# A change to a kernel

A Trainium2 kernel in Tile. Each change is traced through the code before it is run; then its result is given, and at the end why.

## The inputs

From the reference program:

~~~python
D_MODEL = 1024
BATCH = 1
SEQ = 1024
DEPTH = 2
GRID_W = 64
CTX_LEN = 256
N_MOD = 6
EPS = 1e-6
ROPE_THETA = 10000.0
BLOCK = 128
CONV_DIM = 512
MLA_HEADS = 8
MLA_Q_LORA = 256
MLA_KV_LORA = 128
MLA_NOPE = 64
MLA_ROPE = 32
MLA_V = 64
SWA_HEADS = 16
SWA_KV_HEADS = 4
SWA_HEAD_DIM = 64
WINDOW = 128
N_EXPERTS = 16
EC_CAPACITY = 2
D_FF_EXPERT = 1024
AB_SPLITS = [CONV_DIM, 2 * CONV_DIM, 3 * CONV_DIM, 3 * CONV_DIM + MLA_Q_LORA, 3 * CONV_DIM + MLA_Q_LORA + MLA_KV_LORA]
AB_IN = 3 * CONV_DIM + MLA_Q_LORA + MLA_KV_LORA + MLA_ROPE
AB_OUT = CONV_DIM + MLA_HEADS * MLA_V
SWA_QKV = (SWA_HEADS + 2 * SWA_KV_HEADS) * SWA_HEAD_DIM
N_EVEN = (DEPTH + 1) // 2
N_ODD = DEPTH // 2
kernel_name = "hybrid_dit_conv_mla_swa_ecmoe"
_drawn_inputs = setup_inputs
def setup_inputs(seed: int = 0) -> dict:
    key = jax.random.key(seed)
    ks = jax.random.split(key, 32)
    nrm = jax.random.normal
    D, F, E = D_MODEL, D_FF_EXPERT, N_EXPERTS
    f32 = jnp.float32
    return {
        "x": nrm(ks[0], (BATCH, SEQ, D), f32),
        "c": nrm(ks[1], (BATCH, D), f32),
        "ctx": nrm(ks[2], (BATCH, CTX_LEN, D), f32),
        "c_ctx": nrm(ks[3], (D,), f32),
        "mod_w": nrm(ks[4], (DEPTH, D, N_MOD * D), f32) * (0.5 * D ** -0.5),
        "mod_b": nrm(ks[5], (DEPTH, N_MOD * D), f32) * 0.01,
        "norm1_g": 1.0 + 0.01 * nrm(ks[6], (DEPTH, D), f32),
        "norm2_g": 1.0 + 0.01 * nrm(ks[7], (DEPTH, D), f32),
        "ab_w_in": nrm(ks[8], (N_EVEN, D, AB_IN), f32) * D ** -0.5,
        "conv_w": nrm(ks[9], (N_EVEN, 3, CONV_DIM), f32) * 3 ** -0.5,
        "conv_b": nrm(ks[10], (N_EVEN, CONV_DIM), f32) * 0.01,
        "mla_q_norm_g": 1.0 + 0.01 * nrm(ks[11], (N_EVEN, MLA_Q_LORA), f32),
        "mla_w_uq": nrm(ks[12], (N_EVEN, MLA_Q_LORA, MLA_HEADS * (MLA_NOPE + MLA_ROPE)), f32) * MLA_Q_LORA ** -0.5,
        "mla_kv_norm_g": 1.0 + 0.01 * nrm(ks[13], (N_EVEN, MLA_KV_LORA), f32),
        "mla_w_ukv": nrm(ks[14], (N_EVEN, MLA_KV_LORA, MLA_HEADS * (MLA_NOPE + MLA_V)), f32) * MLA_KV_LORA ** -0.5,
        "ab_w_out": nrm(ks[15], (N_EVEN, AB_OUT, D), f32) * AB_OUT ** -0.5,
        "swa_w_qkv": nrm(ks[16], (N_ODD, D, SWA_QKV), f32) * D ** -0.5,
        "swa_sink": nrm(ks[17], (N_ODD, SWA_HEADS), f32) * 0.5,
        "swa_w_out": nrm(ks[18], (N_ODD, SWA_HEADS * SWA_HEAD_DIM, D), f32) * (SWA_HEADS * SWA_HEAD_DIM) ** -0.5,
        "router_w": nrm(ks[19], (DEPTH, D, E), f32) * D ** -0.5,
        "exp_w_gate": nrm(ks[20], (DEPTH, E, D, F), f32) * D ** -0.5,
        "exp_w_up": nrm(ks[21], (DEPTH, E, D, F), f32) * D ** -0.5,
        "exp_w_down": nrm(ks[22], (DEPTH, E, F, D), f32) * F ** -0.5,
        "final_g": 1.0 + 0.01 * nrm(ks[23], (D,), f32),
    }
def setup_inputs(seed=0):
    import zlib
    import numpy as np
    out = dict(_drawn_inputs(seed))
    spreads = {}
    factors = {'ctx': 8.452,
     'mod_b': 4.027,
     'norm1_g': 22.716,
     'norm2_g': 64.0,
     'conv_b': 200.0,
     'mla_q_norm_g': 200.0,
     'mla_w_uq': 10.469,
     'mla_kv_norm_g': 200.0,
     'swa_sink': 8.0,
     'final_g': 200.0,
     'c_ctx': 3.152,
     'mla_w_ukv': 3.641,
     'swa_w_qkv': 2.741,
     'swa_w_out': 2.749}
    for name, (base, spread) in spreads.items():
        noise = np.random.default_rng([zlib.crc32(name.encode()), seed]).standard_normal(out[name].shape)
        drawn = base * np.exp(spread * noise) if base else spread * noise
        out[name] = __import__('jax').numpy.asarray(drawn.astype(out[name].dtype))
    for name, factor in factors.items():
        out[name] = (out[name] * factor).astype(out[name].dtype)
    return out
~~~

## The kernel

This version passes the check below. Parts that the changes do not touch are left out, as marked.

~~~python
import numpy as np
from functools import partial
from contextlib import ExitStack, contextmanager
import concourse.bass as bass
from concourse import mybir
from concourse._compat import with_exitstack
from concourse.masks import make_identity
F32 = mybir.dt.float32
QUEUES = {mybir.EngineType.PE, mybir.EngineType.Activation, mybir.EngineType.DVE, mybir.EngineType.Pool, mybir.EngineType.SP}
F32R = mybir.dt.float32r
BF16 = mybir.dt.bfloat16
I32 = mybir.dt.int32
# ... lines 13 to 15 left out
AX = mybir.AxisListType
PSUM = bass.MemoryType.PSUM
DRAM = bass.MemoryType.DRAM
D = 1024
NX = 1024
NC = 256
NT = NX + NC
TC = NC // 128
TX = NX // 128
# ... lines 25 to 32 stand in the diff
SWA_ORDER = [
    ("vh2", 2), ("lo0", 1), ("Q", 0), ("AV1", 2), ("mx2", 1), ("S3", 1), ("Qh", 0), ("vl2", 2),
    ("mu", 3), ("V0", 1), ("e2", 1), ("mx3", 1), ("T1", 1), ("vh0", 1), ("S0", 0), ("AV2", 2),
    ("vl0", 1), ("hi1", 1), ("ee", 2), ("T2", 1), ("e3", 1), ("hi2", 1), ("mx0", 0), ("AV3", 2),
    ("e0", 0), ("lo1", 1), ("AV4", 2), ("lo2", 1), ("S1", 0), ("se", 1), ("T3", 1), ("T0", 0),
    ("ob", 2), ("sum", 2), ("N", 2), ("hi3", 1), ("hi0", 0), ("ot", 2), ("mx1", 0), ("lo3", 1),
# ... lines 39 to 80 left out
def hybrid_block_kernel(ctx, tc, A, out, dbg=None, upto=99):
    nc = tc.nc
    dbg = dbg or {}
    pe, act, dve, pool, sp = nc.tensor, nc.scalar, nc.vector, nc.gpsimd, nc.sync
    def sbuf(name, side=None):
        return tc.tile_pool(name=name, bufs=1, side=side, reuse_waits="tile")
    const = ctx.enter_context(sbuf("const"))
# ... lines 88 to 98 left out
    def bank(tag, name):
        bufs, banks = cur["tags"][tag]
        return cur["p"].tile([128, 512 * banks], F32, tag=tag, bufs=bufs, name=name)
    ident = const.tile([128, 128], F32, name="ident")
    make_identity(nc, ident)
    ones = const.tile([128, 1], F32, name="ones")
    dve.memset(ones, 1.0)
    identr = const.tile([128, 128], F32R, name="identr")
# ... lines 107 to 112 stand in the diff
        act.activation(warm, src, f, scale=0.0)
    rp = ctx.enter_context(sbuf("route"))
    router = {}
# ... lines 116 to 127 left out
    def hilo(hi, lo, src):
        act.copy(hi, src)
# ... lines 130 to 134 left out
    def rstd_steps(pool_, ss, n, dim, tag, out=None):
        v = pool_.tile([128, max(n, 4)], F32, tag=tag + "v", bufs=2, name="v")[:, :n]
        t = pool_.tile([128, max(n, 4)], F32, tag=tag + "t", bufs=2, name="t")[:, :n]
        y = pool_.tile([128, max(n, 4)], F32, tag=tag + "y", bufs=6, name="y")[:, :n]
        dve.tensor_scalar(v, ss, dim * EPS, None, op0=ALU.add)
        yield
        dve.tensor_scalar(y.bitcast(I32), v.bitcast(I32), -0.5, 1597463007.0, op0=ALU.mult, op1=ALU.add)
        yield
        c = 1.0
        for _ in range(3):
# ... lines 145 to 183 left out
    class Ring:
        def __init__(self, raws):
            self.raws, self.turn = list(raws), 0
# ... lines 187 to 191 left out
        def tile(self, shape, dtype=F32):
            p, bufs = self.raws[self.turn]
            self.turn = (self.turn + 1) % len(self.raws)
            return p.tile(shape, dtype, tag="raw", bufs=bufs, name="raw")
    class Ahead:
        def __init__(self):
            self.st = ExitStack()
            self.pool = self.st.enter_context(sbuf("pre0"))
            self.close = self.st.close
            self.yT = self.pool.tile([128, 8, 128], F32, name="yT0")
# ... lines 202 to 204 left out
        def load(self):
            self.raw = [self.read(ring.tile([128, 2, D]), c) for c in range(3)]
            self.first = [ring.tile([128, 2, D], F32R) for _ in range(2)]
            pool.tensor_copy(self.first[0], self.raw[0])
            pool.tensor_sub(self.first[1], self.raw[0], self.first[0].bitcast(F32))
# ... lines 210 to 217 left out
    class Part:
        def __init__(self, cs, l, part, pool_):
            self.cs, self.l, self.part, self.pool = cs, l, part, pool_
            self.w = {}
        def load(self, k):
            self.w[k] = ring.tile([128, 2048])
            sp.dma_start(self.w[k], A["mod_w"][self.l, k * 128:(k + 1) * 128, self.part * 2048:(self.part + 1) * 2048])
# ... lines 225 to 229 left out
        def use(self, k):
# ... lines 231 to 236 left out
        def sum(self):
            dve.tensor_add(self.mb, self.pm, self.mb)
        def store(self):
            for s in range(2):
# ... lines 241 to 248 stand in the diff
            if k == 4:
                self.mb = self.pool.tile([128, 512], F32, tag="modbr", bufs=1, name="modb")
# ... lines 251 to 263 stand in the diff
                        dve.scalar_tensor_tensor(a, w[:, i], cv, a, op0=ALU.mult, op1=ALU.add)
                    else:
                        dve.tensor_scalar(a, w[:, i], cv, None, op0=ALU.mult)
        def sum(self):
            n = 64 * len(self.ss)
            pm, mb = bank(self.tag, "pm"), self.mb
            for j in range(2 * len(self.ss)):
                pe.matmul(pm[32 * j:32 * j + 32, :], ones.to_broadcast([128, 32]),
                          self.acc[j // 2][:, j % 2 * 512:j % 2 * 512 + 512], start=True, stop=True)
            dve.tensor_add(mb[:n], pm[:n, :], mb[:n])
            for s in self.ss:
# ... lines 275 to 281 stand in the diff
        n = 0
        for load in loads[:ahead]:
            load()
        for load, use in todo:
            yield
            use()
            if load:
                n += 1
                for more in loads[n + ahead - 1:n + ahead]:
                    more()
# ... lines 292 to 298 stand in the diff
            p = bank("B", "ptr")
            for j in range(min(4, n - b)):
                pe.transpose(p[:, j * 128:(j + 1) * 128], src[:, (b + j) * 128:(b + j + 1) * 128], ident)
            outs.append(p)
        return outs
    def layer0_conv(hp, wp, cp):
        hT = [[hp.tile([128, 8, 256], F32R, name=f"hT{g}_{i}") for i in range(2)] for g in range(5)]
# ... lines 306 to 310 left out
        dve.tensor_copy(cs, csil.rearrange("p (k s) -> p k s", s=2).unsqueeze(3).to_broadcast([128, 8, 2, 16]))
        cols = hp.tile([128, 2, 2, 8], F32, name="cols0")
        ngc = hp.tile([128, 8], F32, name="ngc")
        class Group:
            def __init__(self, g):
                self.g, self.s, self.p, self.diag, self.r = g, 1 if g == 0 else 0, {}, True, None
            def load(self):
                self.x = ring.tile([128, 2, D])
                sp.dma_start(self.x, A["xin"][self.g * 256:(self.g + 1) * 256, :].rearrange("(t p) n -> p t n", p=128))
            def sq(self, i):
                if not i:
                    self.ss = cp.tile([128, 2], F32, tag="ssx", bufs=2, name="ssx")
                junk = cp.tile([128, D], F32, tag="junk", bufs=1, name="junk")
                act.activation(junk, self.x[:, i], AF.Square, accum_out=self.ss[:, i:i + 1])
            def norm(self):
                r = yield from rstd_steps(cp, self.ss, 2, D, "rx")
# ... lines 327 to 364 left out
        class Chunk:
            def __init__(self, c0, n):
                self.c0, self.n, self.raw, self.wh, self.wl = c0, n, [], [], []
            def load(self, i):
                raw = ring.tile([128, 4, self.n])
                sp.dma_start(raw, A["w_in"][i * 512:(i + 1) * 512, self.c0:self.c0 + self.n].rearrange("(k p) c -> p k c", p=128))
                self.raw += [raw[:, :2], raw[:, 2:]]
# ... lines 372 to 430 left out
        while between:
# ... lines 432 to 437 left out
        rest = modulations([Row(0, r, ss, cp, ring.tile, "C") for r, ss in ROWS], 2)
        calls = [0]
        for j in range(4):
            w = chunks[j]
            if j == 1:
                table(AF.Exp)
# ... lines 444 to 448 left out
            def proj(f, g):
                p = bank("A", "pc")[:, :256]
                for k in range(8):
                    mm3(p, w.wh[k][:, f * 128:(f + 1) * 128], w.wl[k][:, f * 128:(f + 1) * 128],
# ... lines 453 to 459 stand in the diff
                yy = y[:, yo:yo + n]
                dve.tensor_scalar(yy, z[:, zo - 1:zo - 1 + n], cw[:, j, 0:1], None, op0=ALU.mult)
                dve.scalar_tensor_tensor(yy, z[:, zo:zo + n], cw[:, j, 1:2], yy, op0=ALU.mult, op1=ALU.add)
                dve.scalar_tensor_tensor(yy, z[:, zo + 1:zo + 1 + n], cw[:, j, 2:3], yy, op0=ALU.mult, op1=ALU.add)
            def gate(g, p):
                sl = slice(g * 256, (g + 1) * 256)
                dve.scalar_tensor_tensor(y[:, sl], y[:, sl], cw[:, j, 3:4], p, op0=ALU.add, op1=ALU.mult)
            for g in range(5):
# ... lines 468 to 485 left out
                act.copy(gcs[:, sl], proj(1, g))
# ... lines 487 to 513 left out
    def latents(lp, hT, w, rest, kvT, kT, latT):
# ... lines 515 to 520 left out
        class Latent:
            def __init__(self, g):
                self.g = g
                self.ss = lp.tile([128, 4], F32, tag="ssl", bufs=2, name="ssl")
                self.p, self.q, self.lat = {}, {}, {}
# ... lines 526 to 592 left out
    def layer0_mixer():
# ... lines 594 to 596 left out
        with sbuf("l0h") as hp, sbuf("l0w") as wp:
            with sbuf("l0c") as cp, sbuf("rawx", side="right") as rx:
                ring.more([(rx, 3)] * 3)
                hT, chunk, rest = layer0_conv(hp, wp, cp)
# ... lines 601 to 611 left out
        with sbuf("l0a") as ap_, sbuf("l0t") as tp:
# ... lines 613 to 616 left out
            class Head:
                ops = {}
                def K(self, h, j, tag):
# ... lines 620 to 624 left out
                    if j in (0, 2, 4):
                        c0 = j * 256
# ... lines 627 to 727 left out
            with sbuf("l0b") as bp, psum("l0s", S=(2, 2), M=(1, 1), T=(2, 1), O=(1, 1)):
                class Pair:
                    def __init__(self, h, g):
                        self.h, self.g = h, g
                        self.mxm = bp.tile([128, 2], F32, tag="mx", bufs=4, name="mx")
                        self.sm = [bp.tile([128, 3], F32, tag="sm", bufs=8, name="sm") for _ in range(2)]
                        self.P, self.Sb, self.last, self.PT = {}, {}, {}, None
# ... lines 735 to 746 left out
                    def S(self, u, c):
                        if c == "a":
                            self.Sb[u] = bank("S", "psc")
                        c0 = 0 if c == "a" else 512
# ... lines 751 to 759 left out
                    def eM(self, u):
                        act.activation(self.probabilities(u)[:, NT - 256:], self.Mb[:, u * 256:u * 256 + 256], AF.Exp,
                                       bias=self.sm[u][:, 2:3], accum_out=self.sm[u][:, 0:1])
                    def e(self, u):
                        act.activation(self.probabilities(u)[:, :1024], self.Sb[u], AF.Exp,
                                       bias=self.sm[u][:, 2:3], accum_out=self.sm[u][:, 1:2])
                    def sum(self, u):
# ... lines 767 to 808 left out
                class Few(Pair):
                    def __init__(self, h):
                        self.h, self.g = h, 0
                        self.mxm, self.sms = [bp.tile([128, 2], F32, tag=t, bufs=2, name=t) for t in ("fmx", "fsm")]
                        self.P = bp.tile([128, 2, NC], F32, tag="fP", bufs=1, name="fP")
                        self.PT = [bp.tile([128, TC, 256], F32R, tag=f"fpt{i}", bufs=1, name=f"fpt{i}") for i in range(2)]
# ... lines 815 to 823 left out
                    def sum(self):
# ... lines 825 to 843 left out
                for step in range(steps_):
# ... lines 845 to 849 left out
                    for name, late in MLA_ORDER:
# ... lines 851 to 853 left out
                        stem, _, i = name.partition("@")
# ... lines 855 to 868 left out
    class Weights:
        def __init__(self, l, ring, split):
            self.ring, self.split = ring, split
            self.more, self.less, self.tile = ring.more, ring.less, ring.tile
            self.raw, self.ready = [], []
            self.todo = []
            for e in range(E):
                for n in range(2):
                    for c in range(2):
                        for w in ("exp_w_gate", "exp_w_up"):
                            self.todo.append(A[w][l, e, c * 512:(c + 1) * 512, n * 512:(n + 1) * 512])
                for c in range(4):
                    cs = slice(c * 256, (c + 1) * 256)
                    w = A["exp_w_down"][l, e]
                    self.todo.append(w[cs, :] if e < E - 1 else w[:, cs])
        def load(self, n=1):
            for src in self.todo[:n]:
                raw = self.tile([128, src.shape[0] // 128, src.shape[1]])
                sp.dma_start(raw, src.rearrange("(k p) f -> p k f", p=128))
                self.raw.append(raw)
            del self.todo[:n]
# ... lines 890 to 897 left out
        def convert(self, n, eng=None):
            for _ in range(n):
                self.ready.append(self.parts(self.raw.pop(0), eng))
        def get(self, eng=None):
            if not self.ready:
                if not self.raw:
                    self.load()
                self.convert(1, eng)
            return self.ready.pop(0)
    class OutWeights:
        def __init__(self, name, w_dram, bufs):
            self.st = ExitStack()
            self.pool = self.st.enter_context(sbuf(name))
            self.y_st = ExitStack()
            self.yp = self.y_st.enter_context(sbuf("owy"))
            self.y = None
            self.w_dram, self.bufs, self.raw = w_dram, bufs, []
            self.close = self.st.close
        def load(self, n):
            for c in range(len(self.raw), n):
                raw = self.pool.tile([128, 2, D], F32, tag="raw", bufs=self.bufs, name="raw")
                sp.dma_start(raw, self.w_dram[c * 256:(c + 1) * 256, :].rearrange("(k p) f -> p k f", p=128))
                self.raw.append(raw)
        def parts(self, c, W):
            self.load(c + 1)
# ... lines 923 to 928 left out
    class Out:
        def __init__(self, l, w_out, res_x, res_c, h2x_, acc_x_, W, wp, yp):
            self.yp = yp
            self.l, self.w_out, self.W, self.wp = l, w_out, W, wp
            self.src = lambda t: res_c(t) if t < TC else res_x(t - TC)
            self.acc = lambda t: (acc_c.rearrange("(t j) n -> t (j n)", j=4)[t * 128:(t + 1) * 128, :] if t < TC
                                  else acc_x_[(t - TC) * 128:(t - TC + 1) * 128, :])
# ... lines 936 to 941 stand in the diff
            self.wl.append(l_)
        def gate(self, s):
            g1 = self.wp.tile([128, D], F32, tag="g1", bufs=2 - self.l, name="g1")
            sp.dma_start(g1, mod_row(self.l, s, 2).partition_broadcast(128))
            self.mods[s] = [g1]
        def scale_load(self, s):
            self.ng = self.wp.tile([128, D], F32, tag="h2", bufs=2, name="ng2")
            load_bcast(self.ng, A["norm2_g"], self.l * D, D)
            for i, n in ((4, "A2"), (3, "B2")):
                r = self.wp.tile([128, D], F32, tag=n, name=n)
                sp.dma_start(r, mod_row(self.l, s, i).partition_broadcast(128))
                self.mods[s].append(r)
        def scale(self, s):
            A2 = self.mods[s][1]
            dve.scalar_tensor_tensor(A2, A2, 1.0, self.ng, op0=ALU.add, op1=ALU.mult)
    class OutTile:
        def __init__(self, o, t):
            self.o, self.wp, self.t, self.s, self.pp, self.pt = o, o.wp, t, 1 if t < TC else 0, {}, {}
            self.i = t if t < TC else t - TC
# ... lines 961 to 970 left out
        def hi(self):
            act.copy(self.yh, self.yT)
# ... lines 973 to 985 left out
        def xn(self, n):
            if n == 0:
                self.x = self.wp.tile([128, D], F32, tag="xn", bufs=2, name="xn")
                self.ss = self.wp.tile([128, 2], F32, tag="ss", bufs=2, name="ss")
            ns = slice(n * 512, (n + 1) * 512)
            dve.tensor_tensor(self.x[:, ns], self.pp[n], self.o.mods[self.s][0][:, ns], op=ALU.mult)
# ... lines 992 to 994 left out
        def sq(self, n):
            act.activation(self.pp[n], self.x[:, n * 512:(n + 1) * 512], AF.Square, accum_out=self.ss[:, n:n + 1])
        def norm(self):
            ss = self.wp.tile([128, 1], F32, tag="nss", bufs=2, name="nss")
            dve.tensor_add(ss, self.ss[:, 0:1], self.ss[:, 1:2])
            rstd(self.wp, ss, 1, D, "n", self.o.rr[self.s][:, self.i:self.i + 1])
        def mul(self):
            self.h = self.wp.tile([128, D], F32, tag="h2", bufs=2, name="h2")
            dve.scalar_tensor_tensor(self.h, self.x, self.o.rr[self.s][:, self.i:self.i + 1], self.o.mods[self.s][1],
                                     op0=ALU.mult, op1=ALU.mult)
        def add(self):
            dve.tensor_add(self.h, self.h, self.o.mods[self.s][2])
        def mul_add(self):
            self.h = self.wp.tile([128, D], F32, tag="h2", bufs=2, name="h2")
            act.activation(self.h, self.x, AF.Copy, scale=self.o.rr[self.s][:, self.i:self.i + 1])
            for i, op in ((1, ALU.mult), (2, ALU.add)):
                pool.tensor_tensor(self.h, self.h, self.o.mods[self.s][i], op=op)
        def store(self):
            sp.dma_start(self.o.h2(self.t), self.h)
        def T(self, b):
            self.pt[b] = bank("B", "pxT")
            for j in range(4):
                pe.transpose(self.pt[b][:, j * 128:(j + 1) * 128], self.x[:, (b * 4 + j) * 128:(b * 4 + j + 1) * 128], ident)
        def copy(self, b):
            if b == 0:
# ... lines 1020 to 1031 stand in the diff
            o = Out(l, w_out, res_x, res_c, h2x_, acc_x_, W, wp, [w_out.yp, ys.enter_context(sbuf("owy2"))] if l else [wp])
            tiles = [OutTile(o, t) for t in list(range(TC, TT)) + ([0, 1] if l == 0 else [])]
            o.first = tiles[0]
            def run(g):
                for _ in g:
                    pass
            def take(g, n):
                for _ in range(n):
                    next(g, None)
            if l:
                tiles[0].yh, tiles[0].yl = w_out.y
                tiles[0].load_x()
                o.gate(0)
                tiles[1].load_y()
            else:
                tiles[0].load_y(w_out.yT)
                w_out.last(W)
                tiles[1].load_y()
                tiles[0].load_x()
                o.gate(0)
            o.scale_load(0)
            tk = wp.tile([128, 418], F32, name="tk")
            sp.dma_start(tk, A["route"])
            o.weights(0)
            if l == 0:
                tiles[0].hi()
# ... lines 1058 to 1068 stand in the diff
                    tiles[j + 2].load_y()
                if y:
# ... lines 1071 to 1073 left out
                if z:
                    z.load_x()
                    if z.s not in o.mods:
                        o.gate(z.s)
                m0, m1 = x.M(0, range(8)), x.M(1, range(8))
                if j == 0:
                    z.hi()
                    z.lo()
                    for ks in ([0], [1], [2, 3], [4, 5], [6, 7]):
                        yield from x.M(0, ks)
                        yield from x.M(1, ks)
                    x.xn(0)
                    x.sq(0)
# ... lines 1087 to 1097 stand in the diff
                y.copy(1)
                for _ in range(5):
                    next(m0)
# ... lines 1101 to 1104 left out
                    z.hi()
                if not y.s:
# ... lines 1107 to 1112 stand in the diff
                for _ in range(9):
                    next(m1)
                    yield
                x.T(0)
# ... lines 1117 to 1124 stand in the diff
                    if x.s:
                        o.scale_load(1)
                yield from m1
            def last(y):
# ... lines 1129 to 1131 left out
                y.T(1)
                if not y.s:
# ... lines 1134 to 1139 stand in the diff
                    y.store()
            for j in range(8):
                run(steps(j))
                W.load(W.first.get(j, 0))
                if j == 6:
# ... lines 1145 to 1152 stand in the diff
            else:
                ys.close()
                w_out.y_st.close()
                W.further(3)
                rest = last(tiles[7])
# ... lines 1158 to 1175 stand in the diff
                o.scale(1)
                for y in tiles[8:]:
# ... lines 1178 to 1189 stand in the diff
                pool.dma_start(dbg["xm0"][:NC], acc_c.rearrange("(t j) n -> t (j n)", j=4))
            pool.dma_start(dbg[f"xm{l}"][NC:], acc_x_)
    def load_routers(tag, l, ss, scratch):
        rw = scratch[:, 0].rearrange("p (k e) -> p k e", e=E)
        sp.dma_start(rw, A["router_w"][l].rearrange("(k p) e -> p k e", p=128))
        cs = [(s, scratch[:, 1 + 2 * i, :24].rearrange("p (r k) -> p r k", k=8), scratch[:, 2 + 2 * i]) for i, s in enumerate(ss)]
# ... lines 1196 to 1200 left out
        for s, c, sh in cs:
            dve.scalar_tensor_tensor(c[:, 0], c[:, 0], 1.0, c[:, 1], op0=ALU.add, op1=ALU.mult)
            ra = rp.tile([128, 8, E], F32, tag="rA", bufs=2, name="rA")
            dve.tensor_tensor(ra, rw, c[:, 0].unsqueeze(2).to_broadcast([128, 8, E]), op=ALU.mult)
            dve.tensor_tensor(sh.rearrange("p (k e) -> p k e", e=E), rw, c[:, 2].unsqueeze(2).to_broadcast([128, 8, E]), op=ALU.mult)
            router[l, s] = [ra]
        yield
        for s, c, sh in cs:
            pb = bank(tag, "prb")
            pe.matmul(pb[:, :128], ones.to_broadcast([128, 128]), sh, start=True, stop=True)
# ... lines 1211 to 1237 stand in the diff
        p = bank("B", "paf")
        for j in range(TC):
            pe.transpose(p[:E, j * 128:(j + 1) * 128], aff[:, j, :], ident)
        act.copy(work[0], p[:E, :NC])
# ... lines 1242 to 1252 left out
        p = bank("B", "pidx")
        gi = rp.tile([128, E], I32, tag="cgi", name="cgi")
        gv = rp.tile([128, E], F32, tag="cgv", name="cgv")
        gg = rp.tile([128, 4], I32, tag="cgg", name="cgg")
        for j in range(4):
            js = slice(32 * j, 32 * j + 32)
            pe.matmul(p[js, :E], idf, ident[:E, :E], start=True, stop=True)
            pe.matmul(p[js, E:2 * E], val, ident[:E, :E], start=True, stop=True)
        for j in range(4):
            js = slice(32 * j, 32 * j + 32)
            dve.tensor_scalar(gi[js, :], p[js, :E], 4.0, float(j), op0=ALU.mult, op1=ALU.add)
# ... lines 1264 to 1271 stand in the diff
        pe.transpose(p[:, :128], aff.rearrange("p t e -> p (t e)"), ident)
        work = [wp.tile([128, 128], F32, tag="rwork", bufs=2, name="work") for _ in range(2)]
        act.copy(work[0], p[:, :128])
        val = wp.tile([128, 128], F32, name="rval")
        ids = wp.tile([128, 128], U32, name="rids")
        for r in range(16):
# ... lines 1278 to 1281 left out
            if r < 15:
                dve.match_replace(w2, val[:, rs8], w, -1.0)
# ... lines 1284 to 1290 stand in the diff
        (act if l else sp).dma_start(lists[l].rearrange("(p i) c -> p i c", p=128), pair)
        def backwards(a):
            return bass.AP(tensor=a.tensor, offset=a.offset + 127, ap=[list(a.ap[0]), [-1, 128]])
        m, n = val, 128
        while n > 16:
            n //= 2
            b = wp.tile([max(n, 32), 128], F32, tag="rb", bufs=2, name="rb")
# ... lines 1298 to 1319 left out
        dve.tensor_reduce(tau, c, axis=AX.X, op=ALU.min)
# ... lines 1321 to 1328 left out
        dve.reduce_sum(tc_, tm, axis=AX.X)
        yield
        cm = wp.tile([128, 128], F32, tag="rb", bufs=2, name="rcm")
# ... lines 1332 to 1346 left out
        ind = wp.tile([128, 112], F32, tag="rb", bufs=2, name="rind")
# ... lines 1348 to 1361 left out
        routed[0] = look_up
# ... lines 1363 to 1371 left out
    class Last:
        def __init__(self, idf, pick, y):
            self.idf, self.pick, (self.yh, self.yl) = idf, pick, y
# ... lines 1375 to 1397 left out
    def moe(l, h2x_, acc_x_, routed, W, gates2, extra, last, early=None, then=None, finish=None, lent=None):
        gi, gv, xgs = {}, {}, {}
        XG, XH, HH, YO = CFG[l]
        with sbuf("moe") as mp, psum("mop", A=(4, 1), B=(2, 1), C=(2, 1)):
# ... lines 1402 to 1432 left out
            mods = modulations([Row(1, r, ss, lent, W.tile, "B") for r, ss in ROWS_NEXT], 1) if l == 0 else iter(())
            with tc.manual_schedule(engines=QUEUES):
# ... lines 1435 to 1440 left out
                xT = prep(0)
                if l == 0:
                    W.convert(1)
                    cgi, cgv, cgg = route_ctx(mp, routed[1])
            for e in range(E):
                look_up(e + 5)
                gather(e + 2)
                xh, xl = xT
# ... lines 1449 to 1452 left out
                for n in range(2):
                    pg, pu = bank("A", "pg"), bank("A", "pu")
                    pcg = bank("C", "pcg")[:, :256] if l == 0 else None
                    for c in range(2):
                        gr, gh, gl = W.get()
                        ur, uh, ul = W.get()
                        for j in range(4):
# ... lines 1460 to 1463 left out
                            pe.matmul(pu, xh[:, k], uh[:, j], start=False, stop=False)
                            pe.matmul(pg, xl[:, k], gh[:, j], start=False, stop=k == 7)
# ... lines 1466 to 1472 stand in the diff
                        if e == n == 0 and late:
                            cT = prep_ctx(0)
                        while late:
# ... lines 1476 to 1488 left out
                    if l == 0:
                        csl = mp.tile([64, 256], F32, tag="csl", bufs=1, name="csl")
                        cuc = mp.tile([64, 256], F32, tag="cuc", bufs=1, name="cuc")
                        act.copy(cuc, pcg[64:128, :])
                        act.activation(csl, pcg[:64, :], AF.Silu)
                        dve.tensor_tensor(csl, csl, cuc, op=ALU.mult)
                        p = bank("B", "pct")
                        for j in range(2):
                            pe.transpose(p[:, j * 64:(j + 1) * 64], csl[:, j * 128:(j + 1) * 128], ident[:64, :64])
                        act.copy(chT[:, n * 4:n * 4 + 4, :].rearrange("p (c j) t -> p j c t", j=2),
# ... lines 1499 to 1501 left out
                if e + 1 < E:
                    xT = prep(e + 1)
                    if l == 0 and (e + 1) % 4 == 0:
                        cT = prep_ctx(e + 1)
                if l == 0 and e == E - 1:
                    table(AF.Exp, sil[:, 0:1])
                if e:
                    steps(mods, 1)
                wd = [W.get(pool if e == E - 1 and c % 2 else None) for c in range(4)]
                if e == E - 1:
                    last = last()
                    last.choose(gi[e], mp.tile([128, NX], F32, tag="xg", bufs=XG, name="tokens"))
                    break
                pd = [bank("C", "pd") for _ in range(2)]
# ... lines 1516 to 1534 left out
                pool.indirect_dma_start(out=acc_x_, out_offset=bass.IndirectOffsetOnAxis(ap=gi[e], axis=0),
                                        in_=yo, in_offset=None, compute_op=ALU.add)
# ... lines 1537 to 1568 left out
    def layer1_mixer(st1, last, load_qkv, w_qkv, cols, x_first):
        with sbuf("l1w") as wp, psum("l1p", A=(4, 1), B=(2, 1), C=(2, 1)):
# ... lines 1571 to 1580 left out
            class Tile:
                def __init__(self, t):
                    self.t, self.s, self.pp = t, 1 if t < TC else 0, {}
                    self.rows = slice((t - TC) * 128, (t - TC + 1) * 128)
                def load(self):
                    t = self.t
                    if t in x_first:
                        self.xt = x_first[t]
                    else:
                        self.xt = wp.tile([128, D], F32, tag="xt", bufs=3, name="xt")
                    if self.s:
                        pool.dma_start(self.xt, acc_c.rearrange("(t j) n -> t (j n)", j=4)[t * 128:(t + 1) * 128, :])
                    else:
                        if t not in x_first:
                            pool.dma_start(self.xt, acc_x[self.rows, :])
# ... lines 1596 to 1602 left out
                def add(self):
# ... lines 1604 to 1610 left out
                def sq(self):
                    self.xr = wp.tile([128, D], F32, tag="xr", bufs=2, name="xr")
                    self.ss = wp.tile([128, 1], F32, tag="ss", bufs=3, name="ss")
# ... lines 1614 to 1621 left out
                def parts(self):
                    for b in range(2):
                        bs = slice(b * 4, b * 4 + 4)
                        h = wp.tile([128, 4, 128], F32, tag="h", bufs=2, name="h")
                        for k in range(4):
                            act.activation(h[:, k], self.pt[b][:, k * 128:(k + 1) * 128], AF.Identity,
                                           scale=cols[:, 2 + self.s, b * 4 + k:b * 4 + k + 1],
                                           bias=cols[:, self.s, b * 4 + k:b * 4 + k + 1])
# ... lines 1630 to 1669 left out
            tiles = [Tile(t) for t in (2, 3, 4, 5, 6, 7, 8, 0, 9, 1)]
# ... lines 1671 to 1777 left out
                def __init__(self, i, kv):
                    self.i, self.kv = i, kv
                    lo_b, hi_b = max(0, i - 1), min(TX - 1, i + 1)
                    self.nl = (hi_b - lo_b + 1) * 128
                    self.nk = NC + self.nl
                    self.l0 = NC + lo_b * 128
                    self.blocks = [0, 1] + [TC + b for b in range(lo_b, hi_b + 1)]
                    self.nb = len(self.blocks)
                    self.nm, self.sm, self.se_ = [ap_.tile([128, 4], F32, tag=t, bufs=4, name=t) for t in ("nm", "sm", "se")]
                    self.Sb, self.P, self.last, self.PT = {}, {}, {}, None
# ... lines 1788 to 1906 left out
    with ExitStack() as st:
        split = st.enter_context(sbuf("split0", side="right"))
        W = Weights(0, ring, split)
        W.first = {1: 1, 2: 1, 3: 1}
        gates2, routed = [], {}
        W.gates = lambda: gates2.extend(load_gates2(0, split))
# ... lines 1913 to 1919 left out
            def tile(self, shape, dtype, tag, **_):
                return lp.tile(shape, dtype, tag={"modacc0": "lyh", "modacc1": "lyl", "modbr": "pick"}[tag], bufs=1, name=tag)
# ... lines 1922 to 1934 left out
            steps(load_routers("B", 1, (0,), scratch), 9)
# ... lines 1936 to 1947 left out
        moe(0, h2x, acc_x, routed, W, gates2, EX[0], last, early, ahead, lent=Lent())
# ... lines 1949 to 1953 left out
    with ExitStack() as st:
        ring = st.enter_context(sbuf("ring1", side="right"))
        W = Weights(1, Ring([(ring, 4)] * 4 + [(pre.pool, 4)] * 4), ring)
        W.first = {j: 2 for j in range(1, 5)}
# ... lines 1958 to 1961 left out
        W.further = further
        gates2, routed = [], {}
        W.gates = lambda: gates2.extend(load_gates2(1, ring))
# ... lines 1965 to 1971 left out
                ss = fp.tile([128, TX, 2], F32, name="ss")
# ... lines 1973 to 1980 left out
                    dve.tensor_tensor(x, last.spread(t, 0, "A"), x, op=ALU.add)
                def quarter(c, j):
                    v = xs[j][:, :, c * 256:(c + 1) * 256]
                    dve.tensor_tensor(v, last.quarter(c, j, "A").rearrange("p (t n) -> p t n", t=2), v, op=ALU.add)
# ... lines 1985 to 2088 left out
    arrays, A = {}, {}
    for name, a in _layout({k: np.asarray(v) for k, v in inputs.items()}).items():
        arrays[f"in_{name}_dram"] = a
        A[name] = nc.dram_tensor(f"in_{name}_dram", a.shape, mybir.dt.from_np(a.dtype), kind="ExternalInput").ap()
# ... lines 2093 to 2097 left out
~~~

## The check

Each version is built for the chip and then run in the instruction-level simulator with its race detector on. The run must end, and the outputs must be finite and agree with the reference within bounds. A version can fail by a data race, a semaphore race, a deadlock, NaN or inf, wrong values, a read of memory that it has not written, or a refusal by the build. The simulator fills memory that was never written with NaN and refuses most reads of bytes that still belong to an earlier tile. Tile gives a tile its slot at its first write; tiles of one tag take their slots in the order in which the code first writes them, while other ready work may be reordered; a deadlock over slots is found when the kernel is built. The race detector takes semaphore waits and drains, with what follows from them, as order. Queue order serves between TensorE's matmuls and transposes, except in the row-tile case below; on another engine it does not order a compute instruction's write after an earlier compute instruction's read, whatever the distance. It also counts as data races, when nothing orders them, two engines on one PSUM bank and 32-partition quadrant, reads included; two matmuls from different row tiles of one tiling mode into one bank and quadrant; and two Pool instructions in which different Q7 cores both read or both write the same 16 partitions, the cores being counted from each operand's start partition. A wait on an engine's compute instruction covers its earlier compute instructions. Most reads of SBUF or PSUM bytes last written under another tensor's name are refused, padding included.

## Change 1, to the kernel above

~~~diff
--- before.py
+++ after.py
@@ -25,8 +25,7 @@
 TT = NT // 128
 CFG = [(2, 2, 4, 1), (2, 1, 2, 1)]
 EX = (2, 1)
-ROWS = [(3, (0, 1)), (4, (0, 1)), (2, (0, 1))]
-ROWS_OUT = [(5, (0, 1))]
+ROWS = [(3, (0, 1)), (4, (0, 1)), (2, (0, 1)), (5, (0, 1))]
 ROWS_NEXT = [(0, (0, 1)), (1, (0, 1)), (3, (0,)), (4, (0,)), (2, (0,)), (5, (0,))]
 E = 16
 EPS = 1e-6
@@ -107,6 +106,8 @@
     act.copy(identr, ident)
     identb = const.tile([128, 128], BF16, name="identb")
     act.copy(identb, ident)
+    fold = const.tile([128, E], F32, name="fold")
+    dve.reduce_sum(fold, ident.rearrange("p (q e) -> p e q", q=4)[:, :E], axis=AX.X)
     csil = const.tile([128, 16], F32, name="csil")
     warm = const.tile([128, 1], F32, name="warm")
     def table(f, src=ones):
@@ -241,8 +242,7 @@
                 pool.dma_start(modr[self.l, s, self.part * 2048:(self.part + 1) * 2048].rearrange("(j n) -> j n", j=4),
                                self.mb[16 * s::32, :])
     class Row:
-        def __init__(self, l, r, ss, pool_, tile, tag, n=2):
-            self.n = n
+        def __init__(self, l, r, ss, pool_, tile, tag):
             self.l, self.r, self.ss, self.pool, self.tile, self.tag = l, r, ss, pool_, tile, tag
             self.w = {}
         def load(self, k):
@@ -251,13 +251,13 @@
                 for j in range(2 * len(self.ss)):
                     sp.dma_start(self.mb[32 * j:32 * j + 32, :],
                                  _ap(A["mod_b"], (self.l * 6 + self.r) * D + j % 2 * 512, [[0, 32], [1, 512]]))
-            w = self.w[k] = self.tile([128, self.n, D])
-            sp.dma_start(w, A["mod_w"][self.l, k * 128:(k + self.n) * 128, self.r * D:(self.r + 1) * D].rearrange("(k p) n -> p k n", p=128))
+            w = self.w[k] = self.tile([128, 2, D])
+            sp.dma_start(w, A["mod_w"][self.l, k * 128:(k + 2) * 128, self.r * D:(self.r + 1) * D].rearrange("(k p) n -> p k n", p=128))
         def use(self, k):
             if not k:
                 self.acc = [self.pool.tile([128, D], F32, tag=f"modacc{s}", bufs=1, name="modacc") for s in self.ss]
             w = self.w.pop(k)
-            for i in range(self.n):
+            for i in range(2):
                 for s, a in zip(self.ss, self.acc):
                     cv = csil[:, 2 * (k + i) + s:2 * (k + i) + s + 1]
                     if k + i:
@@ -275,7 +275,7 @@
                 pool.dma_start(modr[self.l, s, self.r * D:(self.r + 1) * D].rearrange("(j n) -> j n", j=2),
                                mb[64 * s:64 * s + 64:32, :])
         def units(self):
-            return [(partial(self.load, k), partial(self.use, k)) for k in range(0, 8, self.n)] + [(None, self.sum)]
+            return [(partial(self.load, k), partial(self.use, k)) for k in range(0, 8, 2)] + [(None, self.sum)]
     def modulations(rows, ahead):
         todo = [u for x in rows for u in x.units()]
         loads = [load for load, _ in todo if load]
@@ -292,7 +292,6 @@
     def steps(gen, n):
         for _ in range(n):
             next(gen, None)
-    steps_of = steps
     def transposes8(src, n=8):
         outs = []
         for b in range(0, n, 4):
@@ -453,7 +452,7 @@
                         hT[g][0][:, k, :], hT[g][1][:, k, :], k == 0, k == 7)
                 if j or g > 1:
                     calls[0] += 1
-                    if calls[0] % 7 in (1, 4):
+                    if calls[0] % 5 in (1, 3):
                         next(rest, None)
                 return p
             def taps(zo, yo, n):
@@ -936,6 +935,12 @@
             self.h2 = lambda t: (h2c[t * 128:(t + 1) * 128, :] if t < TC else h2x_[(t - TC) * 128:(t - TC + 1) * 128, :])
             self.wh, self.wl, self.mods, self.lg = [], [], {}, {}
             self.rr = {s: rp.tile([128, TX], F32, tag="rr", bufs=2, name="rr") for s in range(2)}
+            self.aff = {s: p.tile([128, n, E], F32, tag=f"raff{s}", name="raff") for s, n, p in ((0, TX, wp), (1, TC, rp))[:2 - l]}
+            self.router = {}
+            for s in self.aff:
+                r = self.router[s] = wp.tile([128, 8, 32], F32, tag=("rpair", "rP1")[s], name="rP")
+                dve.memset(r[:, :, E:], 0.0)
+                dve.tensor_copy(r[:, :, :E], router[l, s][0])
         def weights(self, c):
             h_, l_ = self.w_out.parts(c, self.W)
             self.wh.append(h_)
@@ -1020,12 +1025,27 @@
                 self.xT = self.wp.tile([128, 8, 128], F32, tag="xT", bufs=1, name="xT")
             act.copy(self.xT[:, b * 4:b * 4 + 4, :], self.pt[b].rearrange("p (k t) -> p k t", t=128))
         def R(self):
+            p = bank("B", "plT")
+            for k in range(8):
+                q = k % 4 * 32
+                pe.matmul(p[q:q + 32, :128], self.o.router[self.s][:, k], self.xT[:, k], start=k < 4, stop=k >= 4)
+            self.lT = self.wp.tile([128, 128], F32, tag="rb", bufs=2, name="lT")
+            act.copy(self.lT, p[:, :128])
+        def F(self):
             lg = self.o.lg
             if self.s not in lg:
                 lg[self.s] = bank("C", "lg")
-            c0 = self.i * E
-            for k in range(8):
-                pe.matmul(lg[self.s][:, c0:c0 + E], self.xT[:, k], router[self.o.l, self.s][0][:, k], start=k == 0, stop=k == 7)
+            self.lg = lg[self.s][:, self.i * E:(self.i + 1) * E]
+            pe.matmul(self.lg, self.lT, fold, start=True, stop=True)
+        def soft(self):
+            a = self.o.aff[self.s][:, self.i, :]
+            m, d = [self.wp.tile([128, 1], F32, tag=t, bufs=2, name=t) for t in ("rm", "rd")]
+            dve.scalar_tensor_tensor(a, self.lg, self.o.rr[self.s][:, self.i:self.i + 1], router[self.o.l, self.s][1],
+                                     op0=ALU.mult, op1=ALU.add)
+            dve.tensor_reduce(m, a, axis=AX.X, op=ALU.max, negate=True)
+            act.activation(a, a, AF.Exp, bias=m, accum_out=d)
+            dve.reciprocal(d, d)
+            dve.tensor_scalar(a, a, d, None, op0=ALU.mult)
     def mixer_out(l, w_out, res_x, res_c, h2x_, acc_x_, routed, W):
         with sbuf("ow", side="right" if l else None) as wp, psum("owp", A=(4, 1), B=(2, 1), C=(2, 1)), tc.manual_schedule(engines=QUEUES):
             ys = ExitStack()
@@ -1058,11 +1078,6 @@
                 tiles[0].lo()
             for c in range(1, 4):
                 o.weights(c)
-            mods = iter(())
-            if l == 0:
-                def mod_tile(shape):
-                    return wp.tile(shape, F32, tag="modw", bufs=1, name="modw")
-                mods = modulations([Row(0, r, ss, wp, mod_tile, "B", 1) for r, ss in ROWS_OUT], 1)
             def steps(j):
                 x, y, z = tiles[j], tiles[j - 1] if j else None, tiles[j + 1] if j + 1 < len(tiles) else None
                 if j + 2 < len(tiles):
@@ -1087,11 +1102,9 @@
                     x.T(0)
                     x.copy(0)
                     return
-                next(mods, None)
                 for _ in range(9):
                     next(m0)
                     yield
-                next(mods, None)
                 y.T(1)
                 if not y.s:
                     y.norm()
@@ -1107,6 +1120,12 @@
                     if j == 1:
                         o.scale(0)
                     y.mul()
+                for _ in range(4):
+                    next(m0)
+                    yield
+                y.F()
+                if not y.s:
+                    y.soft()
                 yield from m0
                 x.xn(0)
                 x.sq(0)
@@ -1117,8 +1136,6 @@
                 x.copy(0)
                 if z:
                     z.lo()
-                elif l == 0:
-                    W.convert(1, pool)
                 if not y.s:
                     y.add()
                     y.store()
@@ -1134,6 +1151,9 @@
                     y.norm()
                 y.copy(1)
                 y.R()
+                y.F()
+                if not y.s:
+                    y.soft()
                 yield
                 if not y.s:
                     y.mul_add()
@@ -1145,8 +1165,10 @@
                     W.gates()
             if l == 0:
                 rest = steps(8)
-                take(rest, 15)
+                take(rest, 20)
                 def more():
+                    yield
+                    W.convert(1, pool)
                     yield from rest
                     yield from steps(9)
                     yield from last(tiles[9])
@@ -1158,18 +1180,19 @@
                 next(rest)
                 def more():
                     yield from rest
-                    for _ in range(4):
-                        for _ in range(12):
-                            yield
+                    for _ in range(2):
+                        yield
                         W.convert(1, pool)
                         W.load(1)
-            steps_of(mods, 9)
             fill = more()
-            for _ in route_x(wp, o.lg[0], o.rr[0], l, tk, routed):
+            for _ in route_x(wp, o.aff[0], l, tk, routed):
                 next(fill, None)
             run(fill)
+            if l:
+                W.convert(2)
+                W.load(2)
             if l == 0:
-                W.convert(1, pool)
+                W.convert(1)
                 W.load(2)
                 for y in tiles[8:]:
                     y.norm()
@@ -1178,12 +1201,9 @@
                     y.mul()
                     y.add()
                     y.store()
-                g = softmax_experts(wp, o.lg[1], o.rr[1], TC, 0, 1)
-                while 1 not in routed:
-                    try:
-                        next(g)
-                    except StopIteration as done:
-                        routed[1] = done.value
+                for y in tiles[8:]:
+                    y.soft()
+                routed[1] = o.aff[1]
                 table(AF.Silu)
         if f"xm{l}" in dbg:
             if l == 0:
@@ -1211,27 +1231,6 @@
             rb = rp.tile([128, E], F32, tag="rB", bufs=2, name="rB")
             dve.reduce_sum(rb, pb[:, :128].rearrange("p (k e) -> p e k", e=E), axis=AX.X)
             router[l, s].append(rb)
-    def softmax_experts(wp, lg, rr, nt, l, s):
-        W = [128, nt, E]
-        lv = lg[:, :nt * E].rearrange("p (t e) -> p t e", e=E)
-        m = wp.tile([128, nt], F32, tag=f"rm{s}", name="rm")
-        aff = (rp if s else wp).tile(W, F32, tag=f"raff{s}", name="raff")
-        dve.tensor_tensor(aff, lv, rr[:, :nt].unsqueeze(2).to_broadcast(W), op=ALU.mult)
-        yield
-        dve.tensor_tensor(aff, aff, router[l, s][1].unsqueeze(1).to_broadcast(W), op=ALU.add)
-        yield
-        dve.reduce_max(m, aff, axis=AX.X)
-        yield
-        dve.tensor_tensor(aff, aff, m.unsqueeze(2).to_broadcast(W), op=ALU.subtract)
-        act.activation(aff, aff, AF.Exp)
-        yield
-        dve.reduce_sum(m, aff, axis=AX.X)
-        yield
-        dve.reciprocal(m, m)
-        yield
-        dve.tensor_tensor(aff, aff, m.unsqueeze(2).to_broadcast(W), op=ALU.mult)
-        yield
-        return aff
     def route_ctx(wp, aff):
         cap = 2 * NC // E
         work = [wp.tile([E, NC], F32, tag="cwork", bufs=2, name="work") for i in range(2)]
@@ -1264,8 +1263,7 @@
             dve.tensor_copy(gg[js, :], p[js, j:E:4])
         dve.tensor_copy(gv, p[:, E:2 * E])
         return gi, gv, gg
-    def route_x(wp, lg, rr, l, tk, routed):
-        aff = yield from softmax_experts(wp, lg, rr, TX, l, 0)
+    def route_x(wp, aff, l, tk, routed):
         if l == 1:
             table(AF.Silu)
         p = bank("B", "paf")
@@ -1284,7 +1282,7 @@
                 yield
             dve.max_index(ids[:, rs8], val[:, rs8], w)
             yield
-        pair = wp.tile([128, 128, 2], F32, name="rpair")
+        pair = wp.tile([128, 128, 2], F32, tag="rpair", name="rpair")
         act.copy(pair[:, :, 0], val)
         dve.tensor_scalar(pair[:, :, 1].bitcast(I32), ids, tk[:, 417:418], None, op0=ALU.add)
         yield
@@ -1466,7 +1464,7 @@
                             pe.matmul(pu, xl[:, k], uh[:, j], start=False, stop=k == 7)
                         if l == 0:
                             late.append((c, gr, ur))
-                        if e and c:
+                        if e and n and c:
                             steps(mods, 1)
                         if e == n == c == 0:
                             continue
~~~

### Trace

1. The hunks in order.
 - `ROWS` gains row 5 and `ROWS_OUT` goes.
 - New const tile `fold` [128,16].
 - `Row` loses `n` (now fixed at 2); `steps_of` goes.
 - `layer0_conv` pulls `rest` on `calls % 5 in (1, 3)` instead of `% 7 in (1, 4)`.
 - `Out` gains `aff` (tags `raff0`, `raff1`) and padded `router` tiles [128,8,32] (tags `rpair`, `rP1`).
 - `R` writes bank `plT` and tile `lT` (tag `rb`); `F` writes the `lg` bank; `soft` works per tile.
 - `mixer_out` drops its `mods`, `take` goes from 15 to 20, and converts move.
 - `softmax_experts` goes; `route_x` takes `aff`; `pair` takes tag `rpair` explicitly.
 - `moe` steps `mods` on `e and n and c` instead of `e and c`.

2. `fold`. `ident.rearrange("p (q e) -> p e q", q=4)` gives e=32, and `[:, :E]` keeps 16. Summing over q gives 1 at (p, e) where p mod 32 = e < 16. Partitions 16 to 31 of each quadrant have an all-zero row. It is an SBUF tile written by VectorE after `ident` exists, and Tile orders the later TensorE read.

3. `R`. Can the accumulation groups damage one another? k=0..3 go to partitions 0, 32, 64 and 96 with `start=True`; k=4..7 return to the same quadrants with `start=False`. The Trainium skill's PSUM page says a first matmul clears bits for the bank in only the quadrants written, so quadrant 32's start leaves quadrant 0's bits alone. The contraction uses all 128 rows, so these are column tiles, not different row tiles. All of `p[:, :128]` is written before `act.copy`. The padding columns are set by `dve.memset(r[:, :, E:], 0.0)`, so no NaN enters `lT`, and `fold` sums k and k+4 across four quadrants: all eight terms. This closes.

4. `F` and `soft`. Each F starts on columns i*16 of the `lg` bank with a single matmul. Its clear removes bits, not earlier tiles' data, and no later accumulation needs those bits. VectorE reading `lg` beside a later F is a bank conflict unless ordered; Tile serializes a same-bank pair of two engines within a tensor, so the F of tile 1 waits for the soft of tile 0. `soft` takes a negative maximum as `bias`, exponentiates in place with the sum in `d`, then multiplies by the reciprocal: a softmax. `y.norm()` precedes it for image tiles, and for `tiles[8:]` norm precedes the added `y.soft()`.

5. Is `aff[0]` whole when `route_x` transposes it? At l=0, tile 7 is y in `steps(8)`. Its yields before F are 9, then 5 (the tail of that loop is left out), one after `R`, then 4: 19. `take(rest, 20)` resumes past the nineteenth, so F and soft are emitted before `route_x`. At l=1, `next(rest)` runs `last(tiles[7])` through R, F and soft to the first printed yield. The length of `M` is left out; the printed loops need at least 18 yields of it.

6. Tag `rpair`. The padded router of s=0 has 8*32 = 256 floats and `pair` has 128*2 = 256. The pair's first write needs the router's last read, which is R of tile 7, emitted before `route_x`. Context tiles read `rP1`. No cycle follows.

7. Tag `rb`, two slots, now holds `lT` too. Could a wait loop arise when tile 8's R and F, inside `fill`, interleave with the merge's `b` tiles? R(8) is followed by F(8) five yields later, and `lT` is freed by a TensorE instruction. A loop would need a merge instruction ahead of F on TensorE that depends on a later `b`. The merge body is left out, so this stays a possibility only.

8. `rest` in `layer0_conv`. `ROWS` is now four rows of five units: 20. `modulations` yields before each `use`, so the first `next` only loads and 20 units need 21 calls. The callers of `proj` are partly left out. With three projections per group, the count is 9 for j=0 (groups 2 to 4) and 45 for the rest, 54. Residues 1 and 3 modulo 5 occur 22 times in 1..54. The old rule gave 16 for 15 units, needing 16, which agrees. Row 5 is finished before `load_gates2`.

9. Converts. At l=0 two converts remain, one inside `more` and one after. At l=1 two convert/load pairs run in `more`, then `W.convert(2)` and `W.load(2)`: four of each, as earlier. `W.first` has queued eight raw tiles at l=1, so no pop meets an empty list.

10. `mods` in `moe`, l=0. `ROWS_NEXT` has six rows, each `range(0, 8, 2)` plus `sum`: 6*5 = 30 units. The first `next` performs the advance load and stops at the `yield` before unit 1, so 31 calls are needed to finish unit 30. How many are made? `if e and n and c: steps(mods, 1)` fires once per expert for e=1..15, at n=1, c=1: 15. `if e: steps(mods, 1)` fires for e=1..15, the last before `break`: 15. The total is 30. Trip e=1: calls 1 and 2, unit 1 used. Trip e=8: calls 15 and 16, unit 15 used. Trip e=15: calls 29 and 30, unit 29 used. Unit 30 is the `sum` of the last row, `(5, (0,))`. Under the earlier condition the calls were 45, with margin.

11. What does unit 30 write? `sum` adds `pm` to `mb` and stores `modr[1, 0, 5*D:6*D]` through `pool.dma_start`. No other printed line writes those bytes; `ROWS` covers l=0. The layer 1 gates come from `W.gates = lambda: gates2.extend(load_gates2(1, ring))`, called at `j == 6` in `mixer_out`. The body of `load_gates2` is left out, but the second residual gate is row 5. That 4 KiB of DRAM would then be read unwritten, filled with NaN. A call among the left-out lines of `moe` could supply the thirty-first step; no printed line does.

12. Weighing. The routing rewrite holds: quadrant starts, padding, fold and slot reuse all close, and the `rb` interleaving is only possible. The printed step count falls one short on every schedule, leaving layer 1's row 5 modulation unstored before the gates read it. The forecast is a read of memory never written, with the reservation that a left-out drain of `mods` would make it pass.

Verdict before the run: it reads memory that it has not written, or goes out of bounds (chance of passing: 45 in 100).

### Result

The version produced NaN or inf.

~~~text
NonfiniteError: modr_78 has 131072 nan elements, 100%
~~~

## Trying a fix

Steps 10 and 11 found it. The 131072 elements in `modr_78` fit one row of 1024 broadcast to 128 partitions, wholly NaN: likely layer 1's row 5, read by `load_gates2`. A repair must supply call 31 before `last()` runs; experts 1 to 14 keep the thinner cadence.

~~~diff
--- before.py
+++ after.py
@@ -1505,5 +1505,5 @@
                     table(AF.Exp, sil[:, 0:1])
                 if e:
-                    steps(mods, 1)
+                    steps(mods, 2 if e == E - 1 else 1)
                 wd = [W.get(pool if e == E - 1 and c % 2 else None) for c in range(4)]
                 if e == E - 1:
~~~

Calls become 15 + 14 + 2 = 31, so unit 30 sums and stores row 5 before the gates read it. It follows unit 29 directly, loads nothing, and takes one more turn of bank tag B ahead of `last()`, so lent slots should hold. The NaN may have hidden a race in the new routing, such as around `lT` or `lg`, or wrong values in layer 1; those remain the main risk. Chance of passing: 77 in 100.

The patched version passed the check.

The pass confirms that the thirty-first call was missing and that the row it stores is what was read. The patch cures the fault: `sum` of row 5 is now emitted. It gives up only a little of the thinner cadence, one extra call at expert 15. That `load_gates2` is the reader was a guess at left-out lines, marked likely. That call 31 must come before `last()`, and that the lent slots hold until then, rests on left-out lines too; the printed code asks only that the store be issued before the gates read the row. The patched version was not run on a chip.

## Why change 1 failed

The rule is a count: a generator that yields before each unit needs one call more than it has units, and `steps` takes whatever calls it is given without complaint, because `next(gen, None)` neither drains the generator nor reports units left over. It comes from the leading `yield` in `modulations`. Before the change `if e and c:` fired for both values of `n`, which gave 45 calls where 31 are needed; that margin protected the last store.

A chip would be harmed too, by the code: the row would hold whatever DRAM held before. Not run.

The trace in hindsight. Steps 10 and 11 decided it, and they hold. Step 11's doubt that a left-out line of `moe` supplies the thirty-first call is settled: none does.

Steps 5, 7 and 8 rested partly on the unprinted `M`, merge and `proj` callers. The `rb` interleaving of step 7 lies in lines the repair does not touch; the patched version has it and the check found no deadlock there.

To carry over. When a change thins out the calls that drive a background generator, count its units plus the one call that a leading `yield` costs, and compare with the calls that remain, down to the last store.
